# A change to a kernel

A Trainium2 kernel in raw Bass. Each change is traced through the code before it is run; then its result is given, and at the end why.

## The inputs

From the reference program:

~~~python
D_MODEL = 1024
BATCH = 1
SEQ = 1024
DEPTH = 1
DEC_BATCH = 8
DEC_SEQ = 1
PAST_LEN = 1024
PAGE_SIZE = 128
MIX_WIDTH = D_MODEL
HEAD_DIM = 64
CONV_A_WIDTH = MIX_WIDTH // 4
CONV_A_KERNEL = 31
H_DELTA = (3 * MIX_WIDTH) // (8 * HEAD_DIM)
H_FOX = (3 * MIX_WIDTH) // (8 * HEAD_DIM)
DELTA_WIDTH = H_DELTA * HEAD_DIM
FOX_WIDTH = H_FOX * HEAD_DIM
SHORT_CONV = 4
DELTA_CHUNK = 64
Q_BLOCK = 128
FORGET_BIAS_INIT = 2.0
D_FF = ((-(-8 * D_MODEL // 3) + 255) // 256) * 256
SPLITS = [
    CONV_A_WIDTH,
    2 * CONV_A_WIDTH,
    2 * CONV_A_WIDTH + 3 * DELTA_WIDTH,
    2 * CONV_A_WIDTH + 4 * DELTA_WIDTH,
    2 * CONV_A_WIDTH + 4 * DELTA_WIDTH + H_DELTA,
    2 * CONV_A_WIDTH + 4 * DELTA_WIDTH + 2 * H_DELTA,
    2 * CONV_A_WIDTH + 4 * DELTA_WIDTH + 2 * H_DELTA + 3 * FOX_WIDTH,
]
N_IN = SPLITS[-1] + H_FOX
kernel_name = 'hymba_conformer_gdn_fox_step'
~~~

The reference program's inputs, by name, type and shape:

~~~text
x_prompt: float32 [1, 1024, 1024]
x_sample: float32 [8, 1, 1024]
cache_k: float32 [1, 80, 128, 6, 64]
cache_v: float32 [1, 80, 128, 6, 64]
cache_logf: float32 [1, 80, 128, 6]
page_table: int32 [8, 8]
state_conv_a: float32 [1, 8, 30, 256]
state_conv_b: float32 [1, 8, 3, 1152]
state_delta: float32 [1, 8, 6, 64, 64]
w_in: float32 [1, 1024, 3218]
conv_a_w: float32 [1, 31, 256]
conv_a_b: float32 [1, 256]
ln_a_g: float32 [1, 256]
ln_a_b: float32 [1, 256]
conv_b_w: float32 [1, 4, 1152]
a_log: float32 [1, 6]
dt_bias: float32 [1, 6]
norm_b_g: float32 [1, 64]
f_bias: float32 [1, 6]
w_out: float32 [1, 1024, 1024]
g_pre_mix: float32 [1, 1024]
g_post_mix: float32 [1, 1024]
g_pre_ffn: float32 [1, 1024]
g_post_ffn: float32 [1, 1024]
w_gate: float32 [1, 1024, 2816]
w_up: float32 [1, 1024, 2816]
w_down: float32 [1, 2816, 1024]
~~~

## The kernel

This version passes the check below. Parts that the changes do not touch are left out, as marked.

~~~python
from contextlib import ExitStack
import concourse.bass as bass
import numpy as np
from concourse import mybir
F32 = mybir.dt.float32
F32R = mybir.dt.float32r
I32 = mybir.dt.int32
ALU = mybir.AluOpType
ACT = mybir.ActivationFunctionType
AX_X = mybir.AxisListType.X
P = 128
D = 1024
# ... lines 13 to 15 left out
KD = D // P
# ... lines 17 to 20 left out
HD = 64
# ... lines 22 to 72 left out
def semaphores(nc, ctx, *names):
    got = [nc.alloc_semaphore(n) for n in names]
    ctx.own.extend(got)
    return got
# ... lines 77 to 139 left out
def load_pages(eng, m, cache, b, to, signal):
    for g in range(NPAGE):
        page = eng.value_load(m.pages[0:1, b * NPAGE + g:b * NPAGE + g + 1], min_val=0, max_val=NPHYS - 1)
        eng.dma_start(to[:, g], cache[0, bass.ds(page, 1)].rearrange("a t h d -> (a t) (h d)")).then_inc(signal, 16)
def load_rows(eng, m, c, to, signal):
    for e in range(2):
        src = m.rows_dram[e, :, c].unsqueeze(0).broadcast_to([HD, 2, 2 * PAIRS * HD])
        eng.dma_start(to[e * HD:(e + 1) * HD].rearrange("p k n t -> p k (n t)"), src).then_inc(signal, 16)
def load_bias(eng, m, h, to, signal):
    line = m.c_dram[h * NC:(h + 1) * NC].rearrange("t p -> (t p)").unsqueeze(0)
    eng.dma_start(to[:], line.to_broadcast([P, SEQ])).then_inc(signal, 16)
class RowNorm:
    def __init__(self, nc, ctx, tag, off):
# ... lines 153 to 155 left out
        self.squared, self.with_eps, self.rooted, self.inverted, self.chain = semaphores(
# ... lines 157 to 181 left out
class Chain:
    def __init__(self, eng, sem):
        self.eng, self.sem, self.n = eng, sem, 0
    def __call__(self, instruction):
        instruction.then_inc(self.sem, 1)
        self.n += 1
        self.eng.wait_ge(self.sem, self.n)
# ... lines 189 to 205 left out
def load_norm_rows(nc, m, h_hi, h_lo):
    with Phase(nc) as ctx:
# ... lines 208 to 227 left out
        (ident_in, g_in, const_in, params_in, gate_cols_in, w_hi_cut, w_lo_cut, scaled, turned, hi_done, lo_done, multiplied, copied,
         cleared, cols_turned, cols_done, warm, next_cut) = semaphores(
# ... lines 230 to 232 left out
        x_in = semaphores(nc, ctx, *[f"x_in{n}" for n in range(4)])
        w_in = semaphores(nc, ctx, *[f"wv_in{k}" for k in range(KD)])
        w = m.w_in[0].rearrange("(k p) n -> p k n", p=P)
        with nc.Block() as block:
# ... lines 237 to 370 left out
            def _(pe):
# ... lines 372 to 379 left out
                def multiply(c, blocks):
# ... lines 381 to 384 left out
                    for k in blocks:
# ... lines 386 to 409 left out
def project_and_convolve(nc, m, h_hi, h_lo, begun):
    with Phase(nc) as ctx:
# ... lines 412 to 476 left out
        (w_hi, w_lo, multiplied, act_out, conv_links, b_conv, b_raw, silu_done, squared, u_done, zeroed, a_conv,
         a_samples, b_samples, states_in, sum_rooted, sum_inverted, a_squared, a_eps, a_rooted,
         a_inverted, a_centred, a_scaled, filled, emptied_dve, emptied_act, chain, stored, a_stored, b_stored) = semaphores(
# ... lines 480 to 484 left out
        k_stored = semaphores(nc, ctx, *[f"pc_k_stored{b0}" for b0 in range(2)])
        args, exps, ones, logs, gates_done, later_summed, own_done, k_own_stored, gates_stored, inv_hi, head_cut = semaphores(
            nc, ctx, *["gt_" + n for n in ("args", "exps", "ones", "logs", "done", "later_summed", "own_done", "k_own_stored", "stored", "inv_hi", "head_cut")])
        cum_exps, beta_exp_done = semaphores(nc, ctx, "gt_cum_exps", "gt_beta_exp")
# ... lines 489 to 523 left out
        def wait_emptied(eng, n):
            count = len([i for i in range(n + 1) if on_dve(i) == on_dve(n)])
            eng.wait_ge(emptied_dve if on_dve(n) else emptied_act, count)
        def wait_taken(eng, s):
            if s in CONV:
                eng.wait_ge(b_conv, s - CONV[0] + 1)
            else:
                eng.wait_ge(act_out, s + 1 if s < CONV[0] else s + 1 - len(CONV))
# ... lines 532 to 1050 left out
def delta_rule(nc, m):
    with Phase(nc) as ctx:
# ... lines 1053 to 1083 left out
        update, out = 6, 7
        half = lambda e: slice(e * HD, (e + 1) * HD)
# ... lines 1086 to 1092 left out
        (state_zero, keep_ready, qd_ready, diff_added, gram_done, rows_done, uw_done, ws_done, s_done,
         o_done, q_spread, q_exp_done, decay_done, u_copied, w_copied, o_copied, q_copied,
         beta_decayed, lt_done, qk_done, ke_done, kd_done, vb_done, v_new_done, s_added, keys_used,
         first_masked, tt_init) = semaphores(nc, ctx, *["dl_" + n for n in names])
        slot_names = ("x_done", "tt_done", "x_copied", "t_added", "t_turned")
        x_done, tt_done, x_copied, t_added, t_turned = [
            semaphores(nc, ctx, *[f"dl_{n}{s}" for s in range(2)]) for n in slot_names]
        keys_in = semaphores(nc, ctx, *[f"dl_keys_in{p}" for p in range(3)])
        scored = semaphores(nc, ctx, *[f"dl_scored{p}" for p in range(3)])
# ... lines 1102 to 1107 left out
        with nc.Block() as block:
# ... lines 1109 to 1358 left out
            def _(pe):
                def lower_times_t(c, lv):
# ... lines 1361 to 1365 left out
                    for n, e in pair_up:
                        last = pe.matmul(heads(2 * s)[half(e), n], lt[c % 3][half(e), n], tt[c % 3][half(e), 0, n], start=True,
                                         stop=True)
                    last.then_inc(x_done[s], 1)
                def next_t(c, lv):
# ... lines 1371 to 1375 left out
                    for n, e in pair_up:
                        if lv < LEVELS:
                            last = pe.matmul(heads(2 * s)[half(e), n], tt[c % 3][half(e), 1, n], x[s][half(e), n], start=True,
                                             stop=True)
                        else:
                            last = pe.matmul(heads(2 * s + 1)[half(e), n], x[s][half(e), n], tt[c % 3][half(e), 1, n],
# ... lines 1382 to 1386 left out
                def gram(c):
# ... lines 1388 to 1393 left out
                    for n, e in pair_up:
                        i = n % PAIRS
                        into = ps[half(e), stage[n // PAIRS], i * P:(i + 1) * P].rearrange("p (k t) -> p k t", k=2)
                        last = pe.matmul(into, m.proj[half(e), T_KB + i, tokens(c, n)],
                                         m.proj[half(e), T_QB + i:T_KB + i + 1:T_KB - T_QB, tokens(c, n)], start=True,
                                         stop=True)
                    last.then_inc(gram_done, 1)
                def turn_rows(c):
# ... lines 1402 to 1406 left out
                    for bank, t in zip(stage, (T_KB, T_VB)):
                        for n, e in pair_up:
                            last = pe.matmul(heads(bank)[half(e), n], m.proj[half(e), t + n % PAIRS, tokens(c, n)],
                                             m.ident[half(e), half(e)], start=True, stop=True)
                    last.then_inc(rows_done, 1)
                def values_and_keys(c):
# ... lines 1413 to 1416 left out
                    for n, e in pair_up:
                        pe.matmul(heads(stage[0])[half(e), n], tt[c % 3][half(e), 1, n], vb[half(e), n], start=True, stop=True)
                    for n, e in pair_up:
                        last = pe.matmul(heads(stage[1])[half(e), n], ke[half(e), n], tt[c % 3][half(e), 1, n], start=True,
                                         stop=True)
                    last.then_inc(uw_done, 1)
                def from_state(c, b):
# ... lines 1424 to 1428 left out
                    for i in range(PAIRS):
                        for e in range(2):
                            last = pe.matmul(ps[half(e), update, i * HD:(i + 1) * HD], neg_w[half(e), b * PAIRS + i],
                                             m.state[half(e), i], start=True, stop=True)
# ... lines 1433 to 1436 left out
                    for i in range(PAIRS):
                        for e in range(2):
                            pe.matmul(heads(out)[half(e), b * PAIRS + i], m.state[half(e), i],
                                      qd[c % 4][half(e), b * PAIRS + i], start=(i == 0), stop=False,
                                      skip_group_check=True)
                def from_values(c, b):
                    pe.wait_ge(v_new_done, 2 * c + b + 1)
                    for i in range(PAIRS):
                        for e in range(2):
                            last = pe.matmul(ps[half(e), update, i * HD:(i + 1) * HD], kd[c % 2][half(e), b * PAIRS + i],
                                             v_new[half(e), i], start=True, stop=True)
                    last.then_inc(s_done, 1)
                    for i in range(PAIRS):
                        for e in range(2):
                            last = pe.matmul(heads(out)[half(e), b * PAIRS + i], v_new[half(e), i],
                                             qk[c % 4][half(e), b * PAIRS + i], start=False, stop=True,
# ... lines 1453 to 1489 left out
def attend(nc, m):
    with Phase(nc) as ctx:
# ... lines 1492 to 1542 left out
        half = lambda e: slice(e * HD, (e + 1) * HD)
# ... lines 1544 to 1546 left out
        (s_done, masked, maxed, exp_done, filled, emptied_dve, emptied_act, pv_done, y_done, rows_set, sample_mixed,
         qkv_copied, inv_done) = semaphores(
# ... lines 1549 to 1551 left out
        (states_in, ab_ready, keys_ready, logf_added, peaked, diag_done, shifted, p_done, den_summed, dx_used, decayed,
         stored, squared, small_ready, rooted, inverted, hl_zeroed, hi_done, chain, topped, den_chain, gated) = semaphores(
# ... lines 1554 to 1557 left out
        values_in = semaphores(nc, ctx, *[f"as_values_in{s}" for s in range(3)])
        bias_in = [m.first_bias_in] + semaphores(nc, ctx, "at_bias_in1", "at_bias_in2")
# ... lines 1560 to 1596 left out
        for u, (j, i) in enumerate(units):
            blocks = 2 * (i + 1)
            parts = [("turn", u, b0, min(b0 + 4, blocks)) for b0 in range(0, blocks, 4)]
# ... lines 1600 to 1604 left out
            for k in range(max(len(parts), len(side))):
                if k < len(parts):
                    n = add(parts[k], k % 2 == 1)
# ... lines 1608 to 1617 left out
        def wait_filled(eng, what):
            eng.wait_ge(filled, place[what] + 1)
        def wait_emptied(eng, what):
            n = place[what]
            eng.wait_ge(emptied_act if by_act[n] else emptied_dve, sum(a == by_act[n] for a in by_act[:n + 1]))
        with nc.Block() as block:
            @block.sync
            def _(sp):
# ... lines 1626 to 1628 left out
                for e in range(2):
                    for i in range(PAIRS):
                        sp.dma_start(state[half(e), :, i], m.state_delta[0, :, 2 * i + e].rearrange(
# ... lines 1632 to 1635 left out
                for e in range(2):
                    sp.dma_start(m.o_delta_p[0, 0].rearrange("(m e) k v -> e k m v", e=2)[e],
                                 m.state[half(e)]).then_inc(m.final_state_stored, 16)
# ... lines 1639 to 1643 left out
                for e in range(2):
                    for i in range(PAIRS):
                        sp.dma_start(m.o_delta_s[0, :, 2 * i + e].rearrange("b k v -> k b v"),
                                     state[half(e), :, i]).then_inc(stored, 16)
# ... lines 1648 to 1704 left out
            def _(pe):
                def scores(u):
# ... lines 1707 to 1710 left out
                    for b in range(0, n, 512):
                        w = min(512, n - b)
                        for e in range(2):
                            mm = pe.matmul(scores_of(e)[:, b:b + w], m.proj[half(e), T_QC + j, i * P:(i + 1) * P],
                                           m.proj[half(e), T_KC + j, b:b + w], start=True, stop=True)
                            if b + w == n:
                                mm.then_inc(s_done, 1)
                def fill(n):
# ... lines 1719 to 1722 left out
                    if kind == "turn":
                        u, b0, b1 = what[1:]
                        blocks = units[u][1] + 1
                        pe.wait_ge(exp_done, 2 * u + (b1 - 1) // blocks + 1)
                        for c in range(b0, b1):
                            e, b = divmod(c, blocks)
# ... lines 1729 to 1745 left out
                    elif kind == "dx":
# ... lines 1747 to 1751 left out
                        for c in range(2):
                            b = 2 * k + c
                            into = bank[:, c * DW // 2:(c + 1) * DW // 2].rearrange("p (i d) -> p i d", i=PAIRS)
                            for e in range(2):
                                pe.matmul(into[half(e)], m.ident[0:NS, b:b + 1].to_broadcast([NS, HD]),
                                          v_rows[:].rearrange("n (i e d) -> n e i d", i=PAIRS, e=2)[:, e], start=True,
                                          stop=False, skip_group_check=True)
                            for i in range(PAIRS):
                                for e in range(2):
                                    last = pe.matmul(into[half(e), i], keys[half(e), 0, b, i:i + 1].to_broadcast([HD, HD]),
                                                     state[half(e), b, i], start=False, stop=True, skip_group_check=True)
# ... lines 1763 to 1765 left out
                    elif kind == "o":
                        pe.wait_ge(dx_used, 4)
                        for b in range(NS // 2):
                            for i in range(PAIRS):
                                for e in range(2):
                                    at_b = NS // 2 * what[1] + b
                                    last = pe.matmul(bank[half(e), i * NS // 2 + b:i * NS // 2 + b + 1], state[half(e), at_b, i],
                                                     qkv[half(e), i, at_b:at_b + 1], start=True, stop=True)
# ... lines 1774 to 1820 left out
                def values(u):
# ... lines 1822 to 1826 left out
                    for b in range(i + 1):
                        for e in range(2):
                            last = pe.matmul(out[half(e)], m.vtok[:, b, j * P + e * HD:j * P + (e + 1) * HD],
# ... lines 1830 to 1845 left out
            def turned(eng, copy, n):
                u, b0, b1 = items[n][1:]
                wait_filled(eng, items[n])
                if u == 0:
                    eng.wait_ge(qkv_copied, 1)
                if u >= 2:
                    eng.wait_ge(pv_done, u - 1)
                return copy(pt[u % 2][:, b0:b1].rearrange("p b t -> p (b t)"), bank_of(n)[:, 0:(b1 - b0) * P])
            @block.scalar
            def _(act):
# ... lines 1856 to 1860 left out
                def empty(n):
# ... lines 1862 to 1869 left out
                    elif kind == "ab":
                        for e in range(2):
                            last = act.copy(ab_all[half(e)], bank[half(e), 0:NS * 2 * H].rearrange(
# ... lines 1873 to 1936 left out
            def _(dve):
# ... lines 1938 to 1952 left out
                def mix_samples():
# ... lines 1954 to 1957 left out
                    for e in range(2):
                        of_heads = lambda t: t[half(e), :].rearrange("p (b m e) -> p e m b", m=PAIRS, e=2)[:, e]
                        mixed(dve.tensor_tensor(m.fs_v_cols[half(e)], m.fs_v_cols[half(e)], of_heads(m.fs_own_all), ALU.mult))
                        mixed(dve.tensor_tensor(taken[half(e), :, :, e], taken[half(e), :, :, e], m.fs_v_cols[half(e)],
                                                ALU.add))
                        mixed(dve.tensor_tensor(m.yT[half(e), 5:8, SEQ:T], taken[half(e), :, :, e], of_heads(m.fs_den),
# ... lines 1964 to 2063 left out
def mix_and_feed(nc, m):
    with Phase(nc) as ctx:
# ... lines 2066 to 2073 left out
        pairs = NF // 2
        TH = T // 2
        TQ = TH // 2
        KH = KD // 2
        BLOCK = KH * TH * 4
        STAT = KH * P * 4
# ... lines 2080 to 2091 left out
        low, high = slice(0, KH), slice(KH, KD)
# ... lines 2093 to 2095 left out
        t1_hi, t3_hi, t4_hi, b22_hi, t2_hi, t2_lo = [
            at(f"h2_{n}", [P, KH, TH], F32R, offset=far + k * BLOCK)
            for k, n in enumerate(("t1_hi", "t3_hi", "t4_hi", "b22_hi", "t2_hi", "t2_lo"))]
        t2 = at("h2_t2", [P, KH, TH], F32, offset=mid + 16384)
# ... lines 2100 to 2103 left out
        w_hi = [at(f"ff_w_hi{s}", [P, KH, P], F32R, offset=near + 2 * s * STAT) for s in range(4)]
        w_lo = [at(f"ff_w_lo{s}", [P, KH, P], F32R, offset=near + (2 * s + 1) * STAT) for s in range(4)]
# ... lines 2106 to 2111 left out
        sums = [at(f"ff_sum{n}", [P, KH, P], F32, offset=mid + n * STAT) for n in range(4)]
# ... lines 2113 to 2120 left out
        m_hi = [at(f"ff_m_hi{s}", [P, TH], F32R, offset=m_at[s]) for s in range(4)]
        m_raw = [at(f"ff_m_raw{s}", [P, TH], F32, offset=m_at[s] + 2080) for s in range(4)]
        m_lo = [at(f"ff_m_lo{s}", [P, TH], F32R, offset=m_at[s] + 2080) for s in range(4)]
        s_hi = [at(f"ff_s_hi{s}", [P, KH * P], F32R, offset=s_at[s]) for s in range(4)]
        s_lo = [at(f"ff_s_lo{s}", [P, KH * P], F32R, offset=s_at[s] + 2048) for s in range(4)]
# ... lines 2126 to 2131 left out
        blocks = [[at(f"ff_a{n}_{k}", [P, KH * P], F32, offset=o) for k, o in enumerate(offsets)]
                  for n, offsets in ((11, a11_at), (12, a12_at), (21, a21_at), (22, a22_at))]
        a11, a12, a21, a22 = blocks
        last_hi = [at(f"ff_last_hi{k}", [P, KH * P], F32R, offset=o) for k, o in enumerate(a11_at)]
        last_lo = [at(f"ff_last_lo{k}", [P, KH * P], F32R, offset=o) for k, o in enumerate(a22_at)]
# ... lines 2137 to 2163 left out
        def stationary(u, n):
            if n == 1:
                return raw[u % 2][:, 0, low]
            if n == 2:
                return raw[u % 2][:, 0, high]
            if n == 4:
                return raw[u % 2][:, 1, high]
            return sums[SUM_OF[n]][:]
        FIRST, SECOND, SEVENTH, SIXTH, FIFTH, THIRD = range(6)
        OPERAND = (0, 1, 5, 4, 3, 2, 6)
        WIDE = 6 * pairs
        STEPS = WIDE + 2 * pairs
        pass_of = lambda j: (j - WIDE) // pairs
# ... lines 2177 to 2183 stand in the diff
        c11, c12, c21, c22 = quarter_of
        in_two = lambda t: t.rearrange("p (g n) -> p g n", g=2)
# ... lines 2186 to 2193 stand in the diff
        early = slice(0, 380)
        other = lambda j: slice(TH + j.start, TH + j.stop)
        (mix_g_in, ff_g_in, o_hi_cut, o_lo_cut, y_hi_cut, y_lo_cut, mixed, scaled, x1_done, h_done, turned, h2_done,
         own_hi_cut, own_lo_cut, t13_done, tail_done, t2_done, t4_done, moving_hi, moving_lo, b22_lo_cut) = semaphores(
            nc, ctx, *["mo_" + n for n in (
                "mix_g_in", "ff_g_in", "o_hi_cut", "o_lo_cut", "y_hi_cut", "y_lo_cut", "mixed", "scaled", "x1_done",
                "h_done", "turned", "h2_done", "own_hi_cut", "own_lo_cut", "t13_done", "tail_done", "t2_done", "t4_done",
                "moving_hi", "moving_lo", "b22_lo_cut")])
        x_in = semaphores(nc, ctx, *[f"mo_x_in{s}" for s in range(2)])
        x1_stored = semaphores(nc, ctx, *[f"mo_x1_stored{s}" for s in range(2)])
        (sum_ready, w_hi_cut, w_lo_cut, multiplied, s1_done, u2_done, u3_done, c11_gated, c11_hidden, c22_done, c21_done,
         c12_done, gated, hidden, step_hi, step_lo, down_done, added, end_turned, end_scaled, sums_set, summed_pool,
         summed_dve, stored, t_summed, t_stored, s3_done, s2_done, s1_sum_done, s4_done, last_hi_cut, last_lo_cut, copied,
         u3_summed, c22_summed) = semaphores(
             nc, ctx, *["ff_" + n for n in (
                 "sum_ready", "w_hi_cut", "w_lo_cut", "multiplied", "s1_done", "u2_done", "u3_done", "c11_gated",
                 "c11_hidden", "c22_done", "c21_done", "c12_done", "gated", "hidden", "step_hi", "step_lo", "down_done",
                 "added", "end_turned", "end_scaled", "sums_set", "summed_pool", "summed_dve", "stored", "t_summed",
                 "t_stored", "s3_done", "s2_done", "s1_sum_done", "s4_done", "last_hi_cut", "last_lo_cut", "copied",
                 "u3_summed", "c22_summed")])
# ... lines 2214 to 2219 stand in the diff
        by_k = lambda w: w[0].rearrange("(k p) n -> p k n", p=P)
        weights = (by_k(m.w_gate), by_k(m.w_up))
        feature = lambda i, f: i + f * pairs
        def own_block(j):
            k = j % pairs
# ... lines 2225 to 2231 stand in the diff
            elif j // pairs == FIFTH:
                eng.wait_ge(s1_sum_done, k + 1)
            elif j // pairs == THIRD:
                eng.wait_ge(s4_done, k + 1)
        with nc.Block() as block:
            @block.sync
            def _(sp):
                def load_x(p):
                    c = chunk_at[p]
                    src = m.x_prompt[0, c * P:(c + 1) * P] if c < NC else m.x_sample[:, 0]
                    sp.dma_start(x[p % 2][0:rows_of(c)], src).then_inc(x_in[p % 2], 16)
                def load_w(u):
                    if u >= 2:
                        sp.wait_ge(w_lo_cut, place[u - 2, 3] + 1)
                    for f in range(2):
                        n = feature(u // 2, f)
                        sp.dma_start(raw[u % 2][:, f], weights[u % 2][:, :, n * P:(n + 1) * P]).then_inc(w_in[u % 2], 16)
                def store_hidden(i):
                    sp.wait_ge(c11_hidden, i + 1)
                    sp.wait_ge(hidden, 3 * (i + 1))
                    for n, (f, a) in enumerate(((0, 0), (1, 0), (1, 1))):
                        sp.dma_start(m.ops_dram[n, i], hid[i % 2][:, f, a].rearrange("p g t -> p (g t)")).then_inc(
                            hid_stored[i % 2], 16)
                def store_sums(i):
# ... lines 2256 to 2261 stand in the diff
                        sp.wait_ge(t_stored, 64 * pairs)
                    k, s = j % pairs, j % 4
                    if j >= WIDE + 4:
                        sp.wait_ge(down_done, 4 * (j - 7))
                    elif j >= 4:
                        sp.wait_ge(down_done, 4 * (j - 3))
                    if j >= WIDE:
                        q = (j - WIDE) % 8
# ... lines 2270 to 2280 stand in the diff
                sp.dma_start(mix_g[:], m.g_post_mix[0:1, :].to_broadcast([P, D])).then_inc(mix_g_in, 16)
                load_x(0)
                load_x(1)
                load_w(0)
                load_w(1)
                for p in range(tiles):
                    sp.wait_ge(x1_done, p + 1)
                    sp.dma_start(m.x1_dram[tokens_at(p)], x[p % 2][0:rows_at(p)]).then_inc(x1_stored[p % 2], 16)
                    if p + 2 < tiles:
                        sp.wait_ge(x1_stored[p % 2], 16 * (p // 2 + 1))
                        sp.wait_ge(h_done, p + 1)
                        load_x(p + 2)
                for s in range(2):
                    sp.wait_ge(x1_stored[s], 16 * len(range(s, tiles, 2)))
                sp.wait_ge(h_done, tiles)
                for i in range(1, pairs):
                    load_w(2 * i)
                    load_w(2 * i + 1)
                    store_hidden(i - 1)
                    store_sums(i - 1)
                sp.wait_ge(w_lo_cut, place[NF - 2, 3] + 1)
# ... lines 2302 to 2312 stand in the diff
                        store_sums(pairs - 1)
                    elif j == 45:
                        sp.dma_start(ff_g[:], m.g_post_ffn[0:1, :].to_broadcast([P, D])).then_inc(ff_g_in, 16)
                    elif 46 <= j < 46 + tiles:
                        c = end_order[j - 46]
                        sp.dma_start(x1[c][0:rows_of(c)], m.x1_dram[tokens(c)]).then_inc(x1_in[c], 16)
                for t, c in enumerate(end_order):
                    if t == ON_DVE:
                        sp.wait_ge(summed_dve, 1)
                    else:
                        sp.wait_ge(summed_pool, t + 1)
                    out = m.o_y_p[0, c * P:(c + 1) * P] if c < NC else m.o_y_s[:, 0]
                    sp.dma_start(out, x1[c][0:rows_of(c)]).then_inc(stored, 16)
# ... lines 2326 to 2328 left out
            def _(pool):
# ... lines 2330 to 2338 left out
                def weight_sums(u, half):
                    a = raw[u % 2]
                    if half == 0:
# ... lines 2342 to 2348 left out
                        pool.tensor_tensor(sums[2][:], a[:, 0, low], a[:, 1, low], ALU.subtract).then_inc(sum_ready, 1)
                        pool.wait_ge(sum_ready, 4 * u + 3)
                        pool.tensor_tensor(sums[3][:], a[:, 0, high], sums[1][:], ALU.subtract).then_inc(sum_ready, 1)
                def operand_sums(i):
                    b11, b12, b21, b22 = [hid[i % 2][:, f, a] for f in range(2) for a in range(2)]
                    t1, t2_sum, t3, t4 = [t_sum[:, n] for n in range(4)]
                    pool.wait_ge(hidden, 3 * (i + 1))
                    pool.wait_ge(c11_hidden, i + 1)
                    if i >= 1:
                        pool.wait_ge(t_stored, 64 * i)
                    pool.tensor_tensor(t1, b12, b11, ALU.subtract).then_inc(t_summed, 1)
                    pool.tensor_tensor(t3, b22, b12, ALU.subtract).then_inc(t_summed, 1)
                    pool.wait_ge(t_summed, 4 * i + 1)
# ... lines 2362 to 2379 stand in the diff
                pool.wait_ge(mixed, tiles)
                weight_sums(0, 0)
                pool.wait_ge(h2_done, 8)
                low_differences(1)
                weight_sums(0, 1)
                pool.wait_ge(t2_done, 1)
                fourth(early)
                pool.wait_ge(t2_done, 2)
                fourth(tail)
                pool.wait_ge(moving_hi, 7)
                j = other(early)
                pool.tensor_tensor(h2_lo[:, high, j], h2[:, high, j], b22_hi[:, :, early].bitcast(F32), ALU.subtract).then_inc(
                    b22_lo_cut, 1)
                for u in range(NF):
                    if u + 1 < NF:
                        weight_sums(u + 1, 0)
                        weight_sums(u + 1, 1)
                    if u % 2 == 1:
                        i = u // 2
                        for n, (done, f, a) in enumerate(((c22_done, 1, 1), (c21_done, 1, 0), (c12_done, 0, 1))):
                            pool.wait_ge(done, u + 1)
                            pool.wait_ge(gated, 3 * i + n + 1)
# ... lines 2402 to 2420 stand in the diff
                    pool.tensor_tensor(c22(n), c22(n), c21(n), ALU.add).then_inc(c22_summed, 1)
                for k in range(pairs):
                    pool.wait_ge(last_hi_cut, k + 1)
                    pool.tensor_tensor(last_lo[k][:], a22[k][:], last_hi[k][:].bitcast(F32), ALU.subtract).then_inc(
                        last_lo_cut, 1)
                for t, c in enumerate(end_order):
                    if t != ON_DVE:
                        n = rows_of(c)
                        pool.wait_ge(x1_in[c], 16)
                        pool.wait_ge(end_scaled, t + 1)
                        pool.tensor_tensor(x1[c][0:n], x1[c][0:n], scaled_rows[t % 4][0:n], ALU.add).then_inc(summed_pool, 1)
            @block.scalar
            def _(act):
# ... lines 2434 to 2461 left out
                        act.wait_ge(t_summed, 4 * (i - 1))
                    act.activation(hid[i % 2][:, 0, 0], in_ps(u, 2), ACT.Silu).then_inc(c11_gated, 1)
                def gate_rest(u, n):
                    done, f, a = ((c22_done, 1, 1), (c21_done, 1, 0), (c12_done, 0, 1))[n]
                    act.wait_ge(done, u + 1)
                    part = hid[u // 2 % 2][:, f, a]
                    act.activation(part, part, ACT.Silu).then_inc(gated, 1)
                def moving_part(to, src):
                    act.copy(to, src).then_inc(moving_hi, 1)
                def cut_step(j):
                    if j >= WIDE:
                        q, n = (j - WIDE) % 8, width_of(j)
                        act.wait_ge(pass_in[q], 16 * ((j - WIDE) // 8 + 1))
# ... lines 2475 to 2484 stand in the diff
                    act.wait_ge(added, n + 1)
                    act.copy(c12(n), c11(n)).then_inc(copied, 1)
                def fifth_out(j, n):
                    act.wait_ge(down_done, 4 * j + n + 1)
                    act.copy(in_two(c22(n)), in_banks(n)).then_inc(copied, 1)
                def square(t):
                    n = rows_of(end_order[t])
                    act.wait_ge(end_turned, t + 1)
                    if t >= 2:
                        act.wait_ge(end.squared, t - 1)
                    end.square(act, ps[0:n, end_banks(t)], halves(junk[t % 2][0:n]), end_order[t], n)
                def take_root(batch):
                    c0, count, _ = batches[batch]
# ... lines 2498 to 2545 left out
                for q in range(4, Q):
                    u, n = tasks[q]
                    if 8 <= q + 3 < Q:
                        cut_w(q + 3)
                    if n == 1:
                        keep_first(u)
                    if n == 2 and u % 2 == 0:
                        gate_first(u)
                    if u % 2 == 0 and n in (4, 3):
                        gate_rest(u, (4, 3).index(n))
                    if u % 2 == 1 and n in (1, 6) and n == (6 if u == 1 else 1):
                        gate_rest(u - 1, 2)
                    if u == NF - 1 and n in (5, 4):
# ... lines 2559 to 2572 stand in the diff
                        act.wait_ge(sums_set, 1)
                    if j in turned_after:
                        square(turned_after[j])
                    if j in stats_after:
                        take_root(stats_after[j])
                square(7)
                square(8)
                take_root(4)
            @block.vector
            def _(dve):
                def cut_y(p):
                    n = rows_at(p)
                    dve.wait_ge(y_hi_cut, p + 1)
                    dve.tensor_tensor(y_lo[:, :, tokens_at(p)], m.yT[:, :, tokens_at(p)], y_hi[p % 2][:, :, 0:n].bitcast(F32),
# ... lines 2587 to 2633 left out
                            dve.wait_ge(t_summed, 4 * (i - 1))
                        to = hid[i % 2][:, f, a]
                    else:
                        if i > 0:
                            dve.wait_ge(hidden, 3 * (i - 1) + k + 1)
                        to = rest[k][:]
                    dve.tensor_tensor(to, (u3 if n == 5 else u2)[:], in_ps(u, n), ALU.add).then_inc(
                        (c22_done, c21_done, c12_done)[k], 1)
                def cut_step(j):
                    dve.wait_ge(step_hi, parts(j) - (j < WIDE))
                    if j >= WIDE:
                        q, n = (j - WIDE) % 8, width_of(j)
                        dve.tensor_tensor(p_lo[q][:, 0:n], p_raw[q][:, 0:n], p_hi[q][:, 0:n].bitcast(F32),
# ... lines 2647 to 2655 stand in the diff
                def add_out(j, n, to):
                    dve.wait_ge(down_done, 4 * j + n + 1)
                    dve.tensor_tensor(in_two(to(n)), in_two(to(n)), in_banks(n), ALU.add).then_inc(added, 1)
                def subtract_out(j, n):
                    part = c21(n)[:, columns_of(j)]
                    dve.wait_ge(down_done, 4 * j + n + 1)
                    dve.wait_ge(c22_summed, n + 1)
                    dve.tensor_tensor(part, part, ps[:, n, 0:width_of(j)], ALU.subtract).then_inc(added, 1)
                def product_out(j, n):
                    product = j // pairs
                    if product == FIRST:
                        first_out(j, n, c11)
                    elif product == SECOND:
                        dve.wait_ge(copied, n + 1)
                        add_out(j, n, c11)
                    elif product == SEVENTH:
                        first_out(j, n, c21)
                    elif product == FIFTH:
                        dve.wait_ge(copied, KH + n + 1)
                        dve.wait_ge(u3_summed, n + 1)
                        dve.tensor_tensor(c12(n), c12(n), c22(n), ALU.add).then_inc(added, 1)
                    elif product in (SIXTH, THIRD):
                        add_out(j, n, c12)
                    else:
                        subtract_out(j, n)
# ... lines 2681 to 2756 left out
                for q in range(5, Q):
                    u, n = tasks[q]
                    if q + 3 < Q:
                        cut_w(q + 3)
                    if n == 6:
                        second_sum(u)
                    elif n == 2 and u % 2 == 1:
                        hide_first(u)
                    elif n == 7:
                        third_sum(u)
                    elif n in (5, 4, 3):
                        last_sum(u, n)
                    if u == NF - 1 and n in (5, 4):
# ... lines 2770 to 2778 stand in the diff
                        dve.wait_ge(ff_g_in, 16)
                    if j in stats_after:
                        stats(stats_after[j])
                stats(4)
                sum_rows(ON_DVE)
            @block.tensor
            def _(pe):
                def mix(p):
                    n = rows_at(p)
                    pe.wait_ge(y_lo_cut, p + 1)
                    if p >= 2:
                        pe.wait_ge(scaled, p - 1)
                    into = wide(rows_banks(p), n)
# ... lines 2792 to 2850 left out
                def product(q):
# ... lines 2852 to 2856 left out
                    for k in range(KH):
                        for i, (a, b) in enumerate(((w_hi, hi), (w_hi, lo), (w_lo, hi))):
                            for g in range(2):
                                last = pe.matmul(into[:, g], a[q % 4][:, k], b[:, k, g * TQ:(g + 1) * TQ],
                                                 start=(fresh and k == 0 and i == 0), stop=(k == KH - 1 and i == 2),
                                                 skip_group_check=True)
                    last.then_inc(multiplied, 1)
                def wait_out(j, n):
                    before = j // pairs
                    if before == FIRST:
                        pe.wait_ge((c11_hidden, u2_done, c21_done, c12_done)[n], pairs if n == 0 else NF)
                    elif j < WIDE:
                        if before == THIRD:
                            pe.wait_ge(copied, KH + n + 1)
                        else:
                            pe.wait_ge(added, 4 * before - 3 + n)
                    elif pass_of(j) == 0:
                        pe.wait_ge(added, 4 * THIRD + n // 2 + 1)
                    else:
                        pe.wait_ge(added, 4 * (THIRD + 1) + n + 1)
                def wide_step(j):
                    k, s = j % pairs, j % 4
                    pe.wait_ge(step_lo, parts(j))
                    for n in range(KH):
                        if k == 0:
                            wait_out(j, n)
                        for r, (w, h) in enumerate(((s_hi, m_hi), (s_hi, m_lo), (s_lo, m_hi))):
# ... lines 2884 to 2887 left out
                        last.then_inc(down_done, 1)
                def pass_step(j):
                    k, q, width = j % pairs, (j - WIDE) % 8, width_of(j)
                    pe.wait_ge(step_lo, parts(j))
                    pe.wait_ge(last_lo_cut, k + 1)
                    for n in range(KH):
# ... lines 2894 to 2899 left out
                        last.then_inc(down_done, 1)
                def end_turn(t):
                    c = end_order[t]
                    n = rows_of(c)
                    if t == 0:
                        pe.wait_ge(added, 4 * (THIRD + 1))
                        pe.wait_ge(c22_summed, KH)
                    elif t == 4:
                        pe.wait_ge(added, 4 * (THIRD + 2))
                    elif t == 7:
                        pe.wait_ge(added, 4 * (THIRD + 3))
# ... lines 2911 to 2925 left out
                for j in range(WIDE):
                    wide_step(j)
                for j in range(WIDE, STEPS):
                    pass_step(j)
                    if j in turned_after:
                        end_turn(turned_after[j])
# ... lines 2932 to 2984 left out
def build(nc, ins, outs):
    m = Mem()
    (m.x_prompt, m.x_sample, m.cache_k, m.cache_v, m.cache_logf, m.page_table, m.state_conv_a, m.state_conv_b,
     m.state_delta, m.w_in, m.conv_a_w, m.conv_a_b, m.ln_a_g, m.ln_a_b, m.conv_b_w, m.a_log, m.dt_bias, m.norm_b_g,
     m.f_bias, m.w_out, m.g_pre_mix, m.g_post_mix, m.g_pre_ffn, m.g_post_ffn, m.w_gate, m.w_up, m.w_down,
# ... lines 2990 to 2993 left out
_INS = ["x_prompt", "x_sample", "cache_k", "cache_v", "cache_logf", "page_table", "state_conv_a", "state_conv_b",
        "state_delta", "w_in", "conv_a_w", "conv_a_b", "ln_a_g", "ln_a_b", "conv_b_w", "a_log", "dt_bias", "norm_b_g",
        "f_bias", "w_out", "g_pre_mix", "g_post_mix", "g_pre_ffn", "g_post_ffn", "w_gate", "w_up", "w_down"]
# ... lines 2997 to 3020 left out
~~~

## The check

Each version is built for the chip and then run in the instruction-level simulator with its race detector on. The run must end, and the outputs must be finite and agree with the reference within bounds. A version can fail by a data race, a semaphore race, a deadlock, NaN or inf, wrong values, a read of memory that it has not written, or a refusal by the build. The simulator fills memory that was never written with NaN and refuses most reads of bytes that still belong to an earlier tile.

## Change 1, to the kernel above

~~~diff
--- before.py
+++ after.py
@@ -2177,7 +2177,7 @@
         columns_of = lambda j: (slice(256, TH), slice(0, 256))[pass_of(j)]
         width_of = lambda j: columns_of(j).stop - columns_of(j).start
         cut_through = lambda j: min(STEPS, j + 4 + max(0, min(3, j - WIDE + 1)))
-        arrived = lambda j: 32 * (j // 4 + 1) if j < 4 * pairs else 32 * pairs + 16 * (j // 4 + 1 - pairs)
+        LEAD = 3
         parts = lambda j: 2 * (j + 1) if j < WIDE else WIDE + j + 1
         quarter_of = (lambda n: acc[:, n, 0:TH], lambda n: acc[:, n, TH:T],
                       lambda n: acc[:, KH + n, 0:TH], lambda n: acc[:, KH + n, TH:T])
@@ -2186,8 +2186,8 @@
         in_banks = lambda n: ps[:, 2 * n:2 * n + 2, 0:TQ]
         end_order = (5, 6, 7, 8, 3, 4, 2, 0, 1)
         batches = ((5, 2, 2), (7, 2, 4), (3, 2, 6), (2, 1, 7), (0, 2, 9))
-        turned_after = {68: 0, 69: 1, 73: 2, 74: 3, 80: 4, 81: 5, 85: 6}
-        stats_after = {69: 0, 76: 1, 81: 2, 85: 3}
+        turned_after = {67: 0, 68: 1, 72: 2, 73: 3, 78: 4, 79: 5, 83: 6}
+        stats_after = {68: 0, 73: 1, 80: 2, 84: 3}
         ON_DVE = tiles - 1
         known = [slice(0, 252), slice(252, 380)]
         tail = slice(380, TH)
@@ -2214,6 +2214,7 @@
         w_in = semaphores(nc, ctx, "ff_w_in0", "ff_w_in1")
         hid_stored = semaphores(nc, ctx, "ff_hid_stored0", "ff_hid_stored1")
         step_in = semaphores(nc, ctx, *[f"ff_step_in{s}" for s in range(4)])
+        block_in = semaphores(nc, ctx, *[f"ff_block_in{s}" for s in range(8)])
         pass_in = semaphores(nc, ctx, *[f"ff_pass_in{s}" for s in range(8)])
         x1_in = semaphores(nc, ctx, *[f"ff_x1_in{c}" for c in range(tiles)])
         g2 = m.cols_a[:, G_PRE_FFN:G_PRE_FFN + KD]
@@ -2225,7 +2226,9 @@
             return (a11, a12, a21, a21, a11, a12)[j // pairs][k][:]
         def wait_stationary(eng, j):
             k = j % pairs
-            if j // pairs == SEVENTH:
+            if j // pairs in (FIRST, SECOND):
+                eng.wait_ge(block_in[j % 8], 16 * (j // 8 + 1))
+            elif j // pairs == SEVENTH:
                 eng.wait_ge(s3_done, k + 1)
             elif j // pairs == SIXTH:
                 eng.wait_ge(s2_done, k + 1)
@@ -2256,6 +2259,11 @@
                     sp.wait_ge(t_summed, 4 * (i + 1))
                     for n in range(4):
                         sp.dma_start(m.ops_dram[3 + n, i], t_sum[:, n].rearrange("p g t -> p (g t)")).then_inc(t_stored, 16)
+                def load_block(j):
+                    f, half = ((0, 0), (1, 0), (0, 1), (1, 1))[j // pairs]
+                    n = feature(j % pairs, f)
+                    sp.dma_start(blocks[j // pairs][j % pairs][:], m.w_down[
+                        0, n * P:(n + 1) * P, half * KH * P:(half + 1) * KH * P]).then_inc(block_in[j % 8], 16)
                 def load_step(j):
                     if j == 10:
                         sp.wait_ge(hid_stored[0], 48 * (pairs // 2 + 1))
@@ -2270,11 +2278,6 @@
                         sp.dma_start(p_raw[q][:, 0:width_of(j)], m.ops_dram[OPERAND[6], k, :, columns_of(j)]).then_inc(
                             pass_in[q], 16)
                         return
-                    if j < 4 * pairs:
-                        f, half = ((0, 0), (1, 0), (0, 1), (1, 1))[j // pairs]
-                        n = feature(k, f)
-                        sp.dma_start(blocks[j // pairs][k][:], m.w_down[
-                            0, n * P:(n + 1) * P, half * KH * P:(half + 1) * KH * P]).then_inc(step_in[s], 16)
                     sp.dma_start(m_raw[s][:], m.ops_dram[OPERAND[j // pairs], k]).then_inc(step_in[s], 16)
                 for k in m.o_first[3:]:
                     sp.dma_start(o_raw[k][:], m.w_out[0, k * P:(k + 1) * P]).then_inc(o_in[k], 16)
@@ -2302,11 +2305,16 @@
                 for s in range(2):
                     sp.wait_ge(hid_stored[s], 48 * (pairs // 2))
                 sp.wait_ge(t_stored, 64 * (pairs - 1))
-                load_step(0)
-                load_step(1)
+                for j in range(2):
+                    load_block(j)
+                    load_step(j)
                 sp.wait_ge(multiplied, place[NF - 1, 2] + 1)
+                for j in range(2, 2 + LEAD):
+                    load_block(j)
                 for j in range(2, STEPS):
                     load_step(j)
+                    if j + LEAD < 4 * pairs:
+                        load_block(j + LEAD)
                     if j == 6:
                         store_hidden(pairs - 1)
                     elif j == 9:
@@ -2362,18 +2370,6 @@
                     pool.tensor_tensor(t2_sum, b22, t1, ALU.subtract).then_inc(t_summed, 1)
                     pool.wait_ge(t_summed, 4 * i + 3)
                     pool.tensor_tensor(t4, t2_sum, b21, ALU.subtract).then_inc(t_summed, 1)
-                def third_stationary(k):
-                    j = SEVENTH * pairs + k
-                    pool.wait_ge(step_in[j % 4], arrived(j))
-                    pool.tensor_tensor(a21[k][:], a11[k][:], a21[k][:], ALU.subtract).then_inc(s3_done, 1)
-                def second_stationary(k):
-                    j = SIXTH * pairs + k
-                    pool.wait_ge(step_in[j % 4], arrived(j))
-                    pool.wait_ge(step_lo, parts(SEVENTH * pairs + k))
-                    pool.tensor_tensor(a21[k][:], a22[k][:], a21[k][:], ALU.subtract).then_inc(s2_done, 1)
-                def first_stationary(k):
-                    pool.wait_ge(s2_done, k + 1)
-                    pool.tensor_tensor(a11[k][:], a21[k][:], a11[k][:], ALU.add).then_inc(s1_sum_done, 1)
                 pool.wait_ge(h2_done, 7)
                 pool.wait_ge(own_lo_cut, 5)
                 low_differences(0)
@@ -2402,19 +2398,9 @@
                             part = hid[i % 2][:, f, a]
                             pool.tensor_tensor(part, part, rest[n][:], ALU.mult).then_inc(hidden, 1)
                         operand_sums(i)
-                for k in range(pairs):
-                    third_stationary(k)
-                for k in range(pairs):
-                    second_stationary(k)
-                    if k >= 5:
-                        first_stationary(k - 5)
-                for k in range(pairs - 5, pairs):
-                    first_stationary(k)
                 for n in range(KH):
                     pool.wait_ge(added, 4 * SIXTH + n + 1)
                     pool.tensor_tensor(c21(n), c21(n), c12(n), ALU.add).then_inc(u3_summed, 1)
-                for k in range(pairs):
-                    pool.tensor_tensor(a12[k][:], a12[k][:], a21[k][:], ALU.subtract).then_inc(s4_done, 1)
                 for n in range(KH):
                     pool.wait_ge(u3_summed, n + 1)
                     pool.wait_ge(added, 4 * FIFTH + n + 1)
@@ -2475,10 +2461,12 @@
                         act.copy(p_hi[q][:, 0:n], p_raw[q][:, 0:n]).then_inc(step_hi, 1)
                         return
                     k, s = j % pairs, j % 4
-                    act.wait_ge(step_in[s], arrived(j))
-                    act.copy(m_hi[s][:], m_raw[s][:]).then_inc(step_hi, 1)
+                    if j >= 4:
+                        act.wait_ge(down_done, 4 * (j - 3))
                     wait_stationary(act, j)
                     act.copy(s_hi[s][:], own_block(j)).then_inc(step_hi, 1)
+                    act.wait_ge(step_in[s], 16 * (j // 4 + 1))
+                    act.copy(m_hi[s][:], m_raw[s][:]).then_inc(step_hi, 1)
                 def keep_last(k):
                     act.copy(last_hi[k][:], a22[k][:]).then_inc(last_hi_cut, 1)
                 def copy_first(n):
@@ -2559,14 +2547,14 @@
                         cut_step((5, 4).index(n))
                 cut_step(2)
                 for j in range(STEPS):
+                    if j == THIRD * pairs - 2:
+                        for n in range(KH):
+                            fifth_out(j + 1, n)
                     for ahead in range(cut_through(j - 1), cut_through(j)):
                         cut_step(ahead)
                     if j == SECOND * pairs - 1:
                         for n in range(KH):
                             copy_first(n)
-                    if j == THIRD * pairs - 1:
-                        for n in range(KH):
-                            fifth_out(j, n)
                     if THIRD * pairs <= j < WIDE:
                         keep_last(j - THIRD * pairs)
                     if j == WIDE:
@@ -2647,9 +2635,23 @@
                                           ALU.subtract).then_inc(step_lo, 1)
                         return
                     s = j % 4
+                    dve.tensor_tensor(s_lo[s][:], own_block(j), s_hi[s][:].bitcast(F32), ALU.subtract).then_inc(step_lo, 1)
+                    dve.wait_ge(step_hi, parts(j))
                     dve.tensor_tensor(m_lo[s][:], m_raw[s][:], m_hi[s][:].bitcast(F32), ALU.subtract).then_inc(step_lo, 1)
-                    dve.wait_ge(step_hi, parts(j))
-                    dve.tensor_tensor(s_lo[s][:], own_block(j), s_hi[s][:].bitcast(F32), ALU.subtract).then_inc(step_lo, 1)
+                def sum_blocks(j):
+                    k = j % pairs
+                    if j // pairs == SEVENTH:
+                        dve.wait_ge(block_in[j % 8], 16 * (j // 8 + 1))
+                        dve.tensor_tensor(a21[k][:], a11[k][:], a21[k][:], ALU.subtract).then_inc(s3_done, 1)
+                    elif j // pairs == SIXTH:
+                        dve.wait_ge(block_in[j % 8], 16 * (j // 8 + 1))
+                        dve.wait_ge(step_lo, parts(SEVENTH * pairs + k))
+                        dve.tensor_tensor(a21[k][:], a22[k][:], a21[k][:], ALU.subtract).then_inc(s2_done, 1)
+                    elif j // pairs == FIFTH:
+                        dve.wait_ge(s2_done, k + 1)
+                        dve.tensor_tensor(a11[k][:], a21[k][:], a11[k][:], ALU.add).then_inc(s1_sum_done, 1)
+                    elif j // pairs == THIRD:
+                        dve.tensor_tensor(a12[k][:], a12[k][:], a21[k][:], ALU.subtract).then_inc(s4_done, 1)
                 def first_out(j, n, to):
                     dve.wait_ge(down_done, 4 * j + n + 1)
                     dve.tensor_copy(in_two(to(n)), in_banks(n)).then_inc(added, 1)
@@ -2770,9 +2772,14 @@
                         cut_step((5, 4).index(n))
                 cut_step(2)
                 for j in range(STEPS):
+                    if j + 4 < WIDE:
+                        sum_blocks(j + 4)
+                    if j < WIDE and j % pairs == pairs - 2 and j // pairs != FIFTH:
+                        for n in range(KH):
+                            product_out(j + 1, n)
                     for ahead in range(cut_through(j - 1), cut_through(j)):
                         cut_step(ahead)
-                    if j % pairs == pairs - 1:
+                    if j % pairs == pairs - 1 and (j >= WIDE or j // pairs == FIFTH):
                         for n in range(KH):
                             product_out(j, n)
                     if j == WIDE:
~~~

### Trace

1. The diff, hunk by hunk.
 - `arrived` goes, `LEAD = 3` comes.
 - `turned_after` and `stats_after` move one or two steps earlier.
 - Eight semaphores `block_in` are added.
 - `wait_stationary` gains a branch for FIRST and SECOND.
 - `load_block` splits the `w_down` loads from `load_step`; SP issues them ahead.
 - Pool loses its stationary sums; DVE gains them as `sum_blocks`.
 - ScalarE's `cut_step` cuts `s_hi` before `m_hi`, with a new `down_done` wait; DVE's order is swapped too.
 - `fifth_out` and `product_out` move before the cuts one step earlier.

2. Constants. D_FF is 2816, so with NF = 22 feature blocks `pairs` is 11, WIDE 66 and STEPS 88. The products start at j = 0, 11, 22, 33, 44, 55. There are 44 blocks.

3. Is every block loaded once? Blocks 0 and 1 come first, then `range(2, 5)` gives 2, 3, 4. In the loop j = 2 gives 5, and j = 40 gives 43. All 44 are issued, in order.

4. Can two loads on one `block_in` be in flight together? The Trainium skill's DMA page warns that two DMAs sharing a semaphore can satisfy a wait early.
 - Block i (i ≥ 7) follows `load_step(i-3)`, which waits `down_done` 4*(i-6), so steps up to i-7 are done.
 - Its predecessor on the semaphore is i-8. Block 8 follows steps 0 and 1, and block 0 was awaited before step 0.
 - Block 30 follows step 23, and DVE waited for block 22 before step 22's cut.
 - Each wait value, for example 16*(22//8+1) = 48, is therefore met by one load only, and the next increment is ordered after the waiter.

5. `step_in` now counts only `m_raw`: 16*(j//4+1), so j = 0 gives 16, j = 30 gives 128 and j = 65 gives 272. The reload of a slot waits `down_done`, 4*(j-3), after the earlier user. The counts agree.

6. Is the `s_hi` slot safe without the operand's arrival? ScalarE now waits `down_done`, 4*(j-3), for j ≥ 4, meaning step j-4 has finished with slot j%4. For j = 2 and 3 the block load follows the `multiplied` wait, so `s_hi[2]` is still written after it. This closes.

7. DVE's side of the cut. `parts(j)-1` = 2j+1 now means `s_hi` done, and `s_lo` follows. The wait for 2j+2 then covers `m_hi`, before `m_lo` overwrites `m_raw` in place. PE waits `step_lo` 2j+2. Both orders match.

8. The sums on DVE. Iteration j does `sum_blocks(j+4)`, while the cuts reach j+3.
 - SEVENTH: the sum for 22 runs in iteration 18, the cut of 22 in iteration 19. Block 22 follows `load_step(19)`, which needs steps up to 15; their cuts are issued. `a11[0]` arrived before step 0's `s_hi`, which DVE has already waited on.
 - SIXTH: the sum for 33 in iteration 29 waits `step_lo` 46 (step 22), already issued by DVE. It overwrites `a21[0]` after both cuts of step 22 read it.
 - FIFTH: the sum for 44 in iteration 40 waits `s2_done` 1, set in iteration 29.
 - THIRD: the sum for 65 in iteration 61 reads `a21[10]`; the earlier `s2_done` wait to 11 (iteration 50) covers that same-engine read after write.
 - DVE's own reads of a summed block pass through ScalarE's wait on `s3_done`, `s2_done` and so on, followed by `step_hi`.

9. Does `keep_last` overwrite a live `a11`? `last_hi[k]` aliases `a11[k]`, last read by step 44+k. ScalarE at iteration 55+k has already cut step 58+k, which waited for step 54+k. Pool's `last_lo`, aliasing `a22[k]`, follows `last_hi_cut`; DVE's sum that read `a22[k]` is ordered before it through `s2_done`. This holds.

10. Can the earlier `product_out` hang? In iteration 9 it waits for step 10; cuts 10 and 11 were made in iterations 7 and 8. PE finishes 10 and at step 11 waits `added` 1+n, supplied there. At 64 it waits for step 65, cut in iteration 62. ScalarE's `fifth_out` at 53 waits for step 54, cut at 51. Step 55 waits `copied` 5..8, which comes from there. FIFTH's DVE output stays at 54, where it needs `u3_summed`; Pool supplies that after `added` 13..16. The outputs at 10, 21, 32, 43, 54, 65, 76 and 87 each occur once. No cycle appears.

11. PSUM. The readers still follow `down_done` for each n, and PE's next use of a bank still waits `added` or `copied`. The page's bank rule is respected.

12. The tail. `end_turn(0)` after step 67 needs `added` 24 (iteration 64) and `c22_summed` 4. Batch 0 needs t = 1, at 68; batch 1 needs t = 3, at 73; batch 2 t = 5, at 79 against 80; batch 3 t = 6, at 83 against 84. t = 4 at 78 needs `added` 28, from iteration 76. If the turn banks alternate, t = 2 at 72 follows the statistics at 68, and t = 4 at 78 those at 73. The body is left out, but the order is consistent.

13. Does the lead let a load hit live memory? Blocks 4, 5 and 6 previously waited for steps 0, 1 and 2, hence for every gate-and-up product. Now they follow only `multiplied` at (NF-1, 2). Block 10 now precedes the `hid_stored[0]` wait in `load_step(10)`. That wait also protects the DRAM read of operand 10, which remains behind it. Whether `a11_at[4..6]` or the later offsets alias buffers still in use stands in lines that are left out. Nothing printed shows an overlap.

14. Space and semaphores. No tensor is added. Eight more semaphores meet the 256 on the core, of which some are reserved; the phase's visible list is on the order of a hundred, and `Phase` keeps its own list.

15. Weighing. No ordering fault follows from the printed lines. The riskiest new access that can be traced is DVE's in-place rewrite of `a21`, closed by `dve.wait_ge(step_lo, parts(SEVENTH * pairs + k))`. The open point is the early load of blocks 4 to 6 into unseen offsets; if it fails, a data race comes first. The forecast is a pass.

Verdict before the run: it passes the check (chance of passing: 68 in 100).

### Result

The version passed the check. It also gave the right result on a Trainium2 chip.

## Why change 1 passed

A near version failed with a data race:

~~~text
RaceCondition: Single-core race (core 0)
WRITE(ff_s_hi0_11583) without proper synchronization with prior op READ(ff_s_hi0_11583) which is DVE instruction #1214, but this WRITE is only synchronized with DVE instructions through #1205.
Prior Instruction I-14973 : DVE TensorTensor wait:S[ff_step_hi]>=1 out=[dt.float32r@ff_s_lo0_11587_set:[[512, 128], [1, 512]]] in=[dt.float32@ff_a11_0_11591_set:[[512, 128], [1, 512]], dt.float32@ff_s_hi0_11583_set:[[512, 128], [1, 512]]] op=AluOpType.subtract  update:S[ff_step_lo]++1
[cut]
~~~

From that version to this one:

~~~diff
--- before.py
+++ after.py
@@ -2462,4 +2462,6 @@
                         return
                     k, s = j % pairs, j % 4
+                    if j >= 4:
+                        act.wait_ge(down_done, 4 * (j - 3))
                     wait_stationary(act, j)
                     act.copy(s_hi[s][:], own_block(j)).then_inc(step_hi, 1)
~~~

The fragile place is reuse of the four `s_hi` slots. In the kernel before the change, `cut_step` waited `step_in` before both copies; the operand load behind that semaphore had waited `down_done` at 4*(j-3), so step j-4 was over. The change moves the `s_hi` copy ahead of that wait. The block's own arrival does not replace it: block 4 is issued after only the `multiplied` wait, with no step finished.

`act.wait_ge(down_done, 4 * (j - 3))` restores the order. For j = 4 it waits for 4, the end of step 0. The tensor engine began step 0 only at `step_lo` 2, and DVE makes that count after `s_lo` and then `m_lo`. So DVE's read and the matmuls' reads both precede the write.

The near version lacks just these two lines. Its message gives a write of `ff_s_hi0` against DVE instruction #1214, which reads `ff_s_hi0` and `ff_a11_0` under `ff_step_hi` >= 1: the `s_lo` subtraction of step 0. The writer is not named; it is likely ScalarE's `s_hi` copy for j = 4. The deciding rule, that an overwrite must be ordered after every earlier reader, comes from the message; the ordering chain comes from the code.

The trace in hindsight. Step 6 decided it: it asked whether the slot is safe without the operand's arrival and closed on the new `down_done` wait. It speaks of step j-4 being finished without naming DVE's read; step 7's `step_lo` 2j+2 supplies that link.

Step 1 is false where it says `turned_after` and `stats_after` "move one or two steps earlier": the second statistics entry goes from 76 to 73, three steps. Its last line is also too broad: `product_out` moves for the outputs of steps 10, 21, 32, 43 and 65, while those of 54, 76 and 87 stay where they were, as step 10 says of 54. Step 15 ranks the rewrite of `a21` as riskiest, while the near run broke on `s_hi`.

Step 13's offsets of blocks 4 to 6 and step 12's turn banks rest on left-out lines; the pass settles both for the simulator's checks.

To carry over. When a copy is moved ahead of a wait on an arrival, check whether that wait also, through the load's own wait, ordered the copy after the slot's previous readers on every engine, and find the line that now does so.
